# A change to a kernel

A Trainium2 kernel in raw Bass. Each change is traced through the code before it is run; then its result is given, and at the end why.

## The inputs

From the reference program:

~~~python
D_MODEL = 1024
BATCH = 1
SEQ = 512
DEPTH = 2
CHUNK = 64
N_MIXERS = 2
POOL_WINDOWS = (2, 4, 8, 16)
N_POOL_GROUPS = len(POOL_WINDOWS)
POOL_GROUP_DIM = D_MODEL // N_POOL_GROUPS
CONV_WIDTH = 3
D_FF = ((8 * D_MODEL // 3 + 255) // 256) * 256
N_SUB = 3
N_MOD = 3
RMS_EPS = 1e-6
N_POOL_LAYERS = (DEPTH + 1) // 2
N_CONV_LAYERS = DEPTH // 2
DEPTH_2 = 1
D_MIX = D_MODEL
SB_HEADS = 8
SB_HEAD_DIM = 64
D_SB = SB_HEADS * SB_HEAD_DIM
D_RG = D_MIX - D_SB
RG_BLOCKS = 8
RG_BLOCK_DIM = D_RG // RG_BLOCKS
CONV_WIDTH_2 = 4
RG_C = 8.0
D_IN_PROJ = 3 * D_SB + 2 * D_RG
Q_BLOCK = 128
PEER_HEADS = 8
PEER_N_KEYS = 128
PEER_N_EXPERTS = PEER_N_KEYS * PEER_N_KEYS
PEER_D_KEY = 256
PEER_HALF = PEER_D_KEY // 2
PEER_TOPK = 16
TOKEN_CHUNK = 128
EPS = 1e-6
_drawn_inputs = setup_inputs
def setup_inputs(seed=0):
    out = dict(first_inputs(seed))
    for name, value in second_inputs(seed + 1).items():
        if name != "x":
            out[name + "_2"] = value
    return out
def setup_inputs(seed=0):
    import zlib
    import numpy as np
    out = dict(_drawn_inputs(seed))
    spreads = {}
    factors = {'q_norm_2': 5.19,
     'k_norm_2': 5.398,
     'rg_b_a_2': 32.041,
     'rg_b_x_2': 8.0,
     'out_norm_sb_2': 9.241,
     'out_norm_rg_2': 9.088,
     'norm_ffn_2': 9.897}
    for name, (base, spread) in spreads.items():
        noise = np.random.default_rng([zlib.crc32(name.encode()), seed]).standard_normal(out[name].shape)
        drawn = base * np.exp(spread * noise) if base else spread * noise
        out[name] = __import__('jax').numpy.asarray(drawn.astype(out[name].dtype))
    for name, factor in factors.items():
        out[name] = (out[name] * factor).astype(out[name].dtype)
    return out
~~~

## The kernel

This version passes the check below. Parts that the changes do not touch are left out, as marked.

~~~python
import concourse.bass as bass
from concourse import mybir
import numpy as np
F32 = mybir.dt.float32
F32R = mybir.dt.float32r
BF16 = mybir.dt.bfloat16
U32 = mybir.dt.uint32
ALU = mybir.AluOpType
ACT = mybir.ActivationFunctionType
AXX = mybir.AxisListType.X
P = 128
T = 512
D = 1024
KT = D // P
FF = 2816
FT = FF // P
# ... lines 17 to 30 left out
NORM_TILES = (8, 8, 8, 8, 8, 8, 8, 8, 0, 0, 8)
ALL_NORMS = (0, 1, 2, 3, 4, 5, 6, 7, 10)
SQ_NORMS = (0, 1, 2, 3, 4, 5, 6, 10)
SPLIT_NORMS = (0, 2, 3, 4, 5, 7, 10)
# ... lines 35 to 51 stand in the diff
N_GROUPS = _at
SMALL = {}
_at = 0
for _name, _n in (("ada_b", 18 * KT), ("norm_g", 6 * KT), ("pool_scale", KT),
# ... lines 56 to 61 left out
for _name, _n in (("norm_mix", KT), ("q_gain", 1), ("k_gain", 1), ("conv_w2", 16), ("conv_b2", 4),
                  ("b_a", 4), ("b_x", 4), ("lam", 4), ("out_gain", KT), ("norm_ffn", KT),
                  ("zero2", KT), ("eps2", 1)):
# ... lines 65 to 67 left out
HEADS = 8
# ... lines 69 to 72 left out
CT = 4
N_PLAIN = 5
BLK, MASK, MEAN_H, IDENT, IOTA = range(N_PLAIN)
TRI, ONES, IDENT_R, FAR = range(4)
AB_COLS = 768
AB_OFF = {1: (0, 384), 3: (384, 512), 2: (512, 768)}
PH = 8
HP = 2 * PH
NK = 128
TOP = 16
# ... lines 83 to 103 left out
UNITS = []
for _h in range(0, HEADS, 2):
    UNITS += [("outer", ((_h, 1, 0), (_h, 3, 384))), ("outer", ((_h + 1, 1, 0), (_h + 1, 3, 384))),
              ("middle", ((_h, 2, 0), (_h + 1, 2, 256))),
# ... lines 108 to 114 stand in the diff
    return c if i is None else i * m + c
def tiles_before(norms, n):
    return sum(NORM_TILES[m] for m in norms if m < n)
def scaled_before(n):
    return KT * XS_NORMS.index(n)
def build(nc, stream, ada, c_rows, smalls, consts, bands_in, smalls2, consts2, keys, u_rows, xin, out):
    KB = 1024
    def place(name, kib, shape, dt):
        return nc.alloc_sbuf_tensor_at(name, shape, dt, offset=base + int(kib * KB))
# ... lines 124 to 161 left out
    gain_sq = place("gain_sq", 98.28125, [P, KT], F32)
    sqsum_g = place("sqsum_g", 123.5, [P, T], F32)
    final_std = place("final_std", 200, [P, T], F32)
    shifts = place("shifts", 98.875, [P, KT, 2], F32R)
# ... lines 166 to 171 stand in the diff
    q_scaled = place("q_scaled", 196, [P, 2, T], F32)
    bands_raw = place("bands_raw", 88, [P, 4, 2 * BAND], F32)
    bands = place("bands", 187.5, [P, 4, 2 * BAND], F32R)
    wide_hi = place("wide_hi", 195.5, [P, KT, P], F32R)
# ... lines 176 to 186 left out
    q_hi = place("q_hi", 100, [P, CT, T], F32R)
    q_lo = place("q_lo", 108, [P, CT, T], F32R)
    k_hi = place("k_hi", 116, [P, CT, T], F32R)
    k_lo = place("k_lo", 124, [P, CT, T], F32R)
# ... lines 191 to 208 left out
    ab_hi = [place(f"ab_hi{a}", at_kb, [P, 2, AB_COLS], F32R) for a, at_kb in enumerate((80, 88))]
    ab_hi_first = place("ab_hi_first", 148, [P, 2, AB_COLS], F32R)
    ab_lo = [place(f"ab_lo{a}", at_kb, [P, 2, AB_COLS], F32R) for a, at_kb in enumerate((168, 174))]
# ... lines 212 to 219 left out
    sq_plain = place("sq_plain", 203.25, [P, N_PLAIN, P], F32)
# ... lines 221 to 262 left out
    we = [place(f"we{s}", at_kb, [P, 2, TD], F32R) for s, at_kb in enumerate((190, 193, 196, 164))]
# ... lines 264 to 269 left out
    psum = [nc.alloc_psum_tensor(f"bank{b}", [P, T], F32) for b in range(8)]
    sems = {}
    def sem(name):
        if name not in sems:
            sems[name] = nc.alloc_semaphore(name)
        return sems[name]
# ... lines 276 to 278 left out
    lo_ready = sem("lo_ready")
# ... lines 280 to 288 left out
    shift_hi_ready = sem("shift_hi_ready")
    shifts_ready = sem("shifts_ready")
    shift_turned = sem("shift_turned")
    pair_scaled = sem("pair_scaled")
# ... lines 293 to 298 stand in the diff
    hhi_ready = sem("hhi_ready")
    h_ready = sem("h_ready")
    silu_ready = sem("silu_ready")
    u_mul = sem("u_mul")
# ... lines 303 to 349 left out
    gelu_ready = sem("gelu_ready")
    rg_done = sem("rg_done")
    vhi_ready = sem("vhi_ready")
    v_ready = sem("v_ready")
    v_done = sem("v_done")
    z_ready = sem("z_ready")
# ... lines 356 to 361 left out
    w32_ready = sem("w32_ready")
    w_ready = sem("w_ready")
    pv_done = sem("pv_done")
    o_ready = sem("o_ready")
# ... lines 366 to 406 left out
    def S2(name, k=0, n=1):
        return small2[:, SMALL2[name] + k:SMALL2[name] + k + n]
# ... lines 409 to 429 left out
    with nc.Block() as block:
        @block.sync
        def _(sp):
            sp.dma_start(small[:, :], smalls).then_inc(const_landed, 16)
            sp.dma_start(mean_d[:, :], consts[:, 0:P]).then_inc(const_landed, 16)
            def load(c, i, m):
                s = c % R
                if c >= R:
                    sp.wait_ge(lo_ready, at(c - R + 1, i, m))
# ... lines 439 to 458 left out
        def _(pool):
            def lo(c, i, m):
                s = c % R
                pool.wait_ge(hi_ready, at(c + 1, i, m))
                pool.tensor_tensor(wlo[:, s, :, :], raw[:, s, :, :], whi[:, s, :, :].bitcast(F32),
                                   ALU.subtract).then_inc(lo_ready, 1)
# ... lines 465 to 474 left out
            pool.wait_ge(rstd_ready, ALL_NORMS.index(7) + 1)
# ... lines 476 to 500 left out
        def _(act):
            def hi(c, i=None, m=0):
# ... lines 503 to 508 left out
                act.activation(whi[:, s, :, :], raw[:, s, :, :], ACT.Copy).then_inc(hi_ready, 1)
# ... lines 510 to 515 left out
            def square(n, k, src=x, t0=0):
# ... lines 517 to 523 left out
                act.activation(sq[:, k % 2, :], src[:, t0 + k, :], ACT.Square).then_inc(sq_ready, 1)
            def scaled_high(n, k):
# ... lines 526 to 530 left out
                act.activation(xs_hi[n][:, k, :], x[:, k, :], ACT.Copy, scale=scale_of(n, k)).then_inc(xs_hi_ready, 1)
            def norm(n, h_out, src=x, t0=0, squared=0, ahead=None):
# ... lines 533 to 536 left out
                act.wait_ge(ms_ready if n else sq_used, ALL_NORMS.index(n) if n else KT)
                act.activation(std[:, :], psum[7][:, :], ACT.Sqrt, bias=S("eps") if n < 7 else S2("eps2")).then_inc(std_ready, 1)
# ... lines 539 to 544 left out
            def h_high(n, k):
                act.activation(hhi[:, k, :], plain(n)[:, k, :], ACT.Identity, bias=shift_of(n, k)).then_inc(hhi_ready, 1)
            def ffn(q):
                g0 = SEG[f"ffn{q}_in"][0]
                it0 = ADA_AT.get(q)
                def tile(j, i, units=False):
# ... lines 551 to 558 left out
                    if q and t == FT * q:
                        act.wait_ge(pair_scaled, 2 * DEFERRED.index(SUB_NORM[q]) + 1)
                        act.activation(silu[:, 0, :], u32[:, 1, :], ACT.Silu, bias=turned_shift[:, 0:1]).then_inc(silu_ready, 1)
# ... lines 562 to 564 left out
                    act.activation(uhi[:, j, :] if i is None else uhi[:, bass.ds(i * BODY + j, 1), :].rearrange("p a t -> p (a t)"), u32[:, j % 2, :], ACT.Copy).then_inc(uhi_ready, 1)
# ... lines 566 to 575 left out
                if q == 3:
                    act.wait_ge(mod_ready, 18)
                    act.dma_start(small2[:, :], smalls2).then_inc(const2_landed, 16)
                    act.dma_start(sq_plain[:, :, :], consts2[:, 0:N_PLAIN, :]).then_inc(const2_landed, 16)
                    act.dma_start(round_raw[:, :], consts2[:, N_PLAIN:, :].rearrange("p a n -> p (a n)")).then_inc(const2_landed, 16)
                    act.wait_ge(const2_landed, 48)
                    act.activation(sq_round[:, :, :].rearrange("p a n -> p (a n)"), round_raw[:, :], ACT.Copy).then_inc(const2_ready, 1)
# ... lines 583 to 585 left out
                for half in range(2):
                    c = g1 + half * (FT // 2) + LOOK
                    hi(c)
                    if q == 0:
# ... lines 590 to 593 left out
                        else:
                            act.wait_ge(const_landed, 64)
                            act.wait_ge(u_ready, FT)
                            act.activation(bands[:, :, :], bands_raw[:, :, :], ACT.Copy).then_inc(bands_hi, 1)
# ... lines 598 to 620 left out
            for half in range(2):
                act.activation(wide_out[:, half * T:(half + 1) * T], psum[6 + half][:, :], ACT.Copy).then_inc(wide_copied, 1)
            act.wait_ge(ms_ready, ALL_NORMS.index(1))
            act.activation(tok_std[:, :], psum[3][:, 0:2 * TT], ACT.Sqrt, bias=S("eps")).then_inc(std_ready, 1)
            hi(SEG["pool"][0] + LOOK)
            for half in range(2):
                for tt in range(TT):
                    act.wait_ge(pool_z, TT * half + tt + 1)
                    act.activation(z_hi[:, tt, half * T:(half + 1) * T], z32[:, tt, :], ACT.Copy).then_inc(pool_hi, 1)
# ... lines 630 to 637 left out
            def conv_tile(j, i):
# ... lines 639 to 644 left out
                if j == 0:
                    act.wait_ge(pair_scaled, 2 * DEFERRED.index(4) + 1)
                    act.activation(cgate[:, 0, :], cv[:, 1, :], ACT.Identity, bias=turned_shift[:, 0:1]).then_inc(cgate_ready, 1)
                else:
                    act.activation(cgate[:, j % 2, :], psum[3 * (j % 2)][:, :], ACT.Copy).then_inc(cgate_ready, 1)
# ... lines 650 to 652 left out
                act.activation(yhi[:, j, :], y32[:, j % 2, :], ACT.Copy).then_inc(yhi_ready, 1)
# ... lines 654 to 666 left out
            act.wait_ge(ms_ready, ALL_NORMS.index(7))
            act.activation(std[:, :], psum[6][:, :], ACT.Sqrt, bias=S("eps_sq")).then_inc(std_ready, 1)
            act.activation(final_std[:, :], psum[7][:, :], ACT.Sqrt, bias=S("eps")).then_inc(std_ready, 1)
# ... lines 670 to 674 left out
            def q_std(t):
# ... lines 676 to 678 left out
                act.activation(qstd[:, :], psum[6 + t % 2][:, :], ACT.Sqrt, bias=S2("eps2")).then_inc(qstd_ready, 1)
            def q_round(t):
                act.wait_ge(qn_ready, t + 1)
                dst = q_hi if t < CT else k_hi
                act.activation(dst[:, t % CT, :], qn[:, t % 2, :], ACT.Copy).then_inc(qhi_ready, 1)
            def round_xc(c):
                act.wait_ge(xc_ready, c + 1)
                act.activation(xc_hi[:, c, :], xc[:, c, :], ACT.Copy).then_inc(xc_hi_ready, 1)
            for t in range(2 * CT):
# ... lines 688 to 691 left out
                else:
                    act.wait_ge(pair_scaled, 2 * DEFERRED.index(7) + t + 1)
                act.activation(qsq[:, t % 2, :], psum[QK_BANK[t]][:, :] if t >= 2 else q_scaled[:, t, :], ACT.Square).then_inc(qsq_ready, 1)
# ... lines 695 to 700 left out
            for c in range(CT):
# ... lines 702 to 709 left out
                act.activation(xpad[:, c % 2, 8:8 + T], psum[XR_BANK[c]][:, :], ACT.Copy).then_inc(xpad_ready, 1)
# ... lines 711 to 719 left out
            def sigmoids(c):
# ... lines 721 to 725 left out
                act.activation(r_gate[:, c, :], psum[b][:, :], ACT.Sigmoid, bias=S2("b_a", c)).then_inc(gates_ready, 1)
                act.activation(i_gate[:, c, :], psum[b + 1][:, :], ACT.Sigmoid, bias=S2("b_x", c)).then_inc(gates_ready, 1)
# ... lines 728 to 738 left out
            for c in range(CT):
                act.wait_ge(a_ready, c + 1)
                act.activation(r_gate[:, c, :], a_dec[:, c, :], ACT.Square).then_inc(a_ready, 1)
            hi(v0 + 2)
            for c in range(CT):
                act.wait_ge(rg_neg, c + 1)
                act.activation(r_gate[:, c, :], tanh_a[:, c, :], ACT.Sqrt, scale=-1.0).then_inc(rg_root, 1)
            hi(v0 + 3)
            for c in range(CT):
                act.wait_ge(pe_groups, gr_group(c) + 1)
                act.activation(gelu_out[:, c, :], psum[GR_BANK[c]][:, :], ACT.Gelu_apprx_tanh).then_inc(gelu_ready, 1)
            act.wait_ge(q_ready, 2 * CT)
            def round_values(st):
                if st < CT - 1:
                    act.wait_ge(v_done, st + 1)
                else:
                    act.wait_ge(pe_groups, v0 + CT)
                act.activation(v_hi[:, st, :], psum[V_BANK[st]][:, :], ACT.Copy).then_inc(vhi_ready, 1)
            act.preload_act_table_set("natural_log_exp_and_others")
            steps = [0]
            def weights(u):
# ... lines 760 to 762 left out
                act.activation(w32[:, u % 2, :], psum[Z_BANK[u % ZN]][:, :], ACT.Exp).then_inc(w32_ready, 1)
            def square_out(j):
                k = OUT_ORDER[j]
                if k < CT:
# ... lines 767 to 779 stand in the diff
                if u >= 2:
                    act.wait_ge(l_ready, u - 1)
                for src, func, kw in ((psum[Z_BANK[u % ZN]][:, :], ACT.Abs, {}), (sp[:, u % 2, :], ACT.Exp, {"scale": -1.0}),
                                      (sp[:, u % 2, :], ACT.Ln, {"bias": one_col[:, :]})):
                    act.activation(sp[:, u % 2, :], src, func, **kw).then_inc(lnx_step, 1)
                    steps[0] += 1
                    if func == ACT.Abs and u >= LAG:
# ... lines 787 to 805 stand in the diff
            for c in range(KT):
                if c:
                    hi(g0 + c + LOOK)
                    square(10, c - 1)
# ... lines 810 to 813 left out
            for t in range(HP):
# ... lines 815 to 818 left out
                if t >= 2:
# ... lines 820 to 822 left out
                    act.activation(qt32[:, t % 2, :], psum[QUERY_BANK[t % 4]][:, :], ACT.Copy).then_inc(query_copied, 1)
                if t == 1:
                    act.wait_ge(h_turned, 1)
                    for half in range(2):
                        act.activation(h_row[:, half * T:(half + 1) * T], psum[6 + half][:, :], ACT.Copy).then_inc(h_row_ready, 1)
# ... lines 828 to 841 left out
            def columns_run(m0, n):
                if m0 == 0:
                    for m in range(4):
                        column(m, None)
                    m0, n = 4, n - 4
                with act.Fori(0, n // 4) as i:
                    for m in range(m0, m0 + 4):
                        column(m, i)
            def weigh(c):
# ... lines 851 to 854 left out
                for k in range(TC):
                    ins = act.activation(hot_w[:, s, k, :], hot_m[:, s, k, :], ACT.Copy, scale=pick_w[:, TC * c + k:TC * c + k + 1])
                ins.then_inc(weights_ready, 1)
            def take_rows(c):
                act.wait_ge(hot_used, c + 1)
                for half in range(2):
                    k = TC * (c % CHUNKS) + 4 * half
                    act.activation(spread[:, :, k:k + 4],
                                   psum[2 * (c % 2) + half][:, :].rearrange("p (m t) -> p m t", t=4), ACT.Copy).then_inc(spread_ready, 1)
# ... lines 864 to 869 left out
            for j in range(DT):
# ... lines 871 to 882 left out
                for k in range(GAPS[j] - 4 * (j == DT - 1)):
                    for p in (2 * k, 2 * k + 1):
                        if j < DT - 1 and p < PIECES:
                            rows = slice(PIECE * p, PIECE * p + PIECE)
# ... lines 887 to 902 left out
            def out_step(m, i=None):
# ... lines 904 to 910 left out
                act.activation(we[m % WSLOTS][:, 0, :], we32[:, m % 2, :], ACT.Copy).then_inc(we_hi_ready, 1)
# ... lines 912 to 931 left out
            for half in range(2):
                act.activation(y[:, 0, half * T:(half + 1) * T], psum[half][:, :], ACT.Copy).then_inc(y0_ready, 1)
# ... lines 934 to 938 left out
            for tt in range(1, TT):
                act.wait_ge(y_sums, tt)
                act.activation(y[:, tt, T:D], psum[2 * tt + 1][:, :], ACT.Copy).then_inc(y_right, 1)
        @block.vector
        def _(dve):
# ... lines 944 to 950 left out
            def ada_finish(it, i=None, m=0):
                dve.wait_ge(ada_used, at(KT * (it + 1), i, KT * m))
                cols = mod[:, it * KT:(it + 1) * KT] if i is None else mod[:, bass.ds(i * KT + it * KT, KT)]
                bias = S("ada_b", it * KT, KT) if i is None else small[:, bass.ds(i * KT + (SMALL["ada_b"] + it * KT), KT)]
                dve.tensor_tensor(cols, ada_dot[:, :], bias, ALU.add).then_inc(mod_ready, 1)
# ... lines 956 to 984 left out
            def inverse_root(n):
                dve.wait_ge(std_ready, ALL_NORMS.index(n) + 1)
                dve.reciprocal(rstd[:, :], std[:, :]).then_inc(rstd_ready, 1)
                dve.wait_ge(rstd_ready, ALL_NORMS.index(n) + 1)
            def split_shift(n):
                shift = mod[:, 3 * n * KT:(3 * n + 1) * KT]
                dve.tensor_copy(shifts[:, :, 0], shift).then_inc(shift_hi_ready, 1)
                dve.wait_ge(shift_hi_ready, DEFERRED.index(n) + 1)
# ... lines 993 to 997 left out
            def scale_pair(n, to, banks, groups):
                dve.wait_ge(pe_groups, groups)
                if n < 6:
                    halves = psum[6][:, 0:4].rearrange("p (g a) -> p a g", a=2)
                    dve.tensor_copy(turned_shift[:, :], halves[:, 1, :]).then_inc(shift_turned, 1)
                    dve.wait_ge(shift_turned, 2 * DEFERRED.index(n) + 1)
                    dve.tensor_tensor(turned_shift[:, :], turned_shift[:, :], halves[:, 0, :], ALU.add).then_inc(shift_turned, 1)
                    dve.wait_ge(shift_turned, 2 * DEFERRED.index(n) + 2)
# ... lines 1006 to 1045 left out
            def ffn(q):
# ... lines 1047 to 1049 left out
                def tile(j, i):
                    g = g0 + 2 * j
                    t = FT * q + j
                    if q and t == FT * q:
                        dve.wait_ge(uhi_ready, t)
                        scale_pair(n, (u32[:, 1, :], u32[:, 0, :]), (4, 5), g + 2)
                        dve.wait_ge(pair_scaled, 2 * DEFERRED.index(n) + 2)
# ... lines 1057 to 1161 left out
            dve.wait_ge(std_ready, ALL_NORMS.index(1) + 1)
            dve.reciprocal(tok_rstd[:, :], tok_std[:, :]).then_inc(rstd_ready, 1)
            dve.wait_ge(rstd_ready, ALL_NORMS.index(1) + 1)
# ... lines 1165 to 1198 left out
            dve.wait_ge(pair_scaled, 2 * DEFERRED.index(4) + 2)
# ... lines 1200 to 1233 left out
            dve.wait_ge(std_ready, ALL_NORMS.index(6) + 1)
            dve.reciprocal(rstd[:, :], std[:, :]).then_inc(rstd_ready, 1)
            dve.wait_ge(rstd_ready, ALL_NORMS.index(6) + 1)
            norm_rest(7, rooted=True)
            scale_pair(7, (q_scaled[:, 0, :], q_scaled[:, 1, :]), (4, 5), SEG["qk"][0] + 2)
            dve.wait_ge(pair_scaled, 2 * DEFERRED.index(7) + 2)
            dve.wait_ge(std_ready, ALL_NORMS.index(7) + 1)
            dve.reciprocal(final_std[:, :], final_std[:, :]).then_inc(rstd_ready, 1)
            dve.memset(xpad[:, :, 0:8], 0.0).then_inc(setup_done, 1)
            def q_low(t):
                dve.wait_ge(qhi_ready, t + 1)
                a, b = (q_hi, q_lo) if t < CT else (k_hi, k_lo)
                dve.tensor_tensor(b[:, t % CT, :], qn[:, t % 2, :], a[:, t % CT, :].bitcast(F32), ALU.subtract).then_inc(q_ready, 1)
            for t in range(2 * CT):
# ... lines 1248 to 1254 left out
                gain = dk(5)[:, 0:1] if t < CT else S2("k_gain")
# ... lines 1256 to 1265 left out
            for c in range(CT):
                dve.wait_ge(xpad_ready, c + 1)
                row = xpad[:, c % 2, :]
                xchained(dve.tensor_scalar(cx[:, 0, :], row[:, 8:8 + T], S2("conv_w2", 3 * CT + c), S2("conv_b2", c), ALU.mult, ALU.add))
                xchained(dve.scalar_tensor_tensor(cx[:, 1, :], row[:, 7:7 + T], S2("conv_w2", 2 * CT + c), cx[:, 0, :], ALU.mult, ALU.add))
                xchained(dve.scalar_tensor_tensor(cx[:, 0, :], row[:, 6:6 + T], S2("conv_w2", CT + c), cx[:, 1, :], ALU.mult, ALU.add))
                dve.scalar_tensor_tensor(xc[:, c, :], row[:, 5:5 + T], S2("conv_w2", c), cx[:, 0, :], ALU.mult, ALU.add).then_inc(xc_ready, 1)
# ... lines 1273 to 1286 left out
            def rg_times_gelu(c):
                dve.wait_ge(gelu_ready, c + 1)
                dve.wait_ge(rg_done, c + 1)
                dve.tensor_tensor(o[:, CT + c, :], o[:, CT + c, :], gelu_out[:, c, :], ALU.mult).then_inc(rg_out, 1)
            def values_low(st):
                dve.wait_ge(rg_done, st + 1)
                dve.wait_ge(vhi_ready, st + 1)
                dve.tensor_tensor(v_lo[:, st, :], psum[V_BANK[st]][:, :], v_hi[:, st, :].bitcast(F32), ALU.subtract).then_inc(v_ready, 1)
            def take_o(h):
# ... lines 1296 to 1301 stand in the diff
                    dve.wait_ge(pv_done, u - 1)
# ... lines 1303 to 1316 stand in the diff
                    hi, lo = (z[:, h % 2, 0:T] for z in (highs_of(h), ab_lo[a]))
                elif kind == "middle":
                    buf = buf.rearrange("p (a n) -> p a n", a=2)
                    hi, lo = (z[:, :, T:AB_COLS] for z in (highs_of(h), ab_lo[a]))
                else:
                    hi, lo = (z[:, h % 2, :] for z in (whole_hi, whole_lo))
                if kind == "whole":
                    if h >= 2:
                        dve.wait_ge(expo_ready, LAST_OF_HEAD[h - 2] + 1)
                elif h >= 4:
                    dve.wait_ge(expo_ready, LAST_OF_HEAD[h // 2 * 2 - 3] + 1)
# ... lines 1328 to 1333 left out
                if u in OUT_LOW_AT:
                    c = SEG["mix_out"][0] + OUT_LOW_AT[u]
                    dve.wait_ge(hi_ready, c + 1)
                    dve.tensor_tensor(wlo[:, c % R, :, :], raw[:, c % R, :, :], whi[:, c % R, :, :].bitcast(F32),
                                      ALU.subtract).then_inc(lo_ready, 1)
            def out_low(j):
                k = OUT_ORDER[j]
                dve.wait_ge(xs_hi_ready, scaled_before(8) + j + 1)
# ... lines 1342 to 1351 stand in the diff
            out_low(KT - 1)
            for r, half in enumerate((1, 0)):
                dve.wait_ge(out_std_ready, r + 1)
                dve.reciprocal(out_rstd[half][:, :], out_std[:, half, :]).then_inc(mix_step, 1)
            dve.wait_ge(mix_step, 2)
            g0 = SEG["mix_out"][0]
            for g in range(KT):
                sb, rg = psum[SB_BANK[g % 4]][:, :], psum[RG_BANK[g % 4]][:, :]
# ... lines 1360 to 1377 left out
            dve.wait_ge(pair_scaled, 2 * (DEFERRED.index(10) - 1) + 2)
            dve.tensor_copy(iota_b[:, :], sq_plain[:, IOTA, :]).then_inc(iota_ready, 1)
# ... lines 1380 to 1419 left out
            for z, (a0, a1, n) in enumerate(PAIRS):
                sel(dve.tensor_scalar(row_at[:, a0:a1], iota_b[:, a0:a1], float(n), float(PAIR_AT[z] - a0 * n), ALU.mult, ALU.add))
            up = SEG["up"][0]
            def lo(c, i=None, m=0):
                s = c % R
                dve.wait_ge(hi_ready, at(c + 1, i, m))
                dve.tensor_tensor(wlo[:, s, :, :], raw[:, s, :, :], whi[:, s, :, :].bitcast(F32), ALU.subtract).then_inc(lo_ready, 1)
# ... lines 1427 to 1442 left out
            def take_turned(j):
                cols = slice(j * P, (j + 1) * P)
# ... lines 1445 to 1447 left out
            def best_pairs(tt):
# ... lines 1449 to 1480 left out
                for half in range(2):
                    marks, values = (iota_b[:, 0:TOP], top_b[:, :, 1, tt, :]) if half else (row_at[:, :], row_step[:, :, tt, :])
# ... lines 1483 to 1511 left out
            dve.wait_ge(lo_ready, up + LOOK + LEAD_AT[TT])
# ... lines 1513 to 1581 left out
        def _(pe):
# ... lines 1583 to 1586 left out
            def row_group(bank, c, i=None, m=0, hi=None, lo=None, first=None, ready=h_ready):
                hi = hhi if hi is None else hi
                lo = hlo if lo is None else lo
                pe.wait_ge(lo_ready, at(c + 1, i, m))
# ... lines 1591 to 1595 left out
            def first_pair(banks, c, first):
                pe.wait_ge(lo_ready, c + 2)
# ... lines 1598 to 1612 left out
            def deferred_pair(n, banks, c):
# ... lines 1614 to 1619 left out
                pe.wait_ge(lo_ready, c + 2)
                pe.wait_ge(x_ready, KT * (min(n, 8) - 1 - (n == 7)) + (7 if n in (5, 10) else 4))
                if shifted:
                    pe.wait_ge(shifts_ready, DEFERRED.index(n) + 1)
# ... lines 1624 to 1646 left out
            def ffn(q, h_first):
# ... lines 1648 to 1667 left out
                def out_group(half, f, i):
                    c = g1 + half * (FT // 2) + f
                    pe.wait_ge(lo_ready, at(c + 1, i, 4))
                    pe.wait_ge(u_ready, at(FT * q + 2 * f + 2, i, 8))
                    last = i is None and f == FT // 2 - 1
# ... lines 1673 to 1713 left out
            pe.wait_ge(lo_ready, pool0 + 2)
# ... lines 1715 to 1720 left out
            for half in range(2):
                pe.wait_ge(xs_hi_ready, scaled_before(1) + 4 * half + 4)
                pe.wait_ge(xs_ready, scaled_before(1) + 4 * half + 4)
                for tt in range(TT):
                    if half == 0 and tt == 2:
                        pe.wait_ge(wide_copied, 2)
                        pe.wait_ge(sq_used, tiles_before(SQ_NORMS, 1) + KT)
                        for m in range(TT):
                            mm = pe.matmul(psum[3][:, 2 * m:2 * m + 2], sqsum[:, P * m:P * m + P], mean_d[:, 0:2], start=True, stop=True,
                                           skip_group_check=True)
                        mm.then_inc(ms_ready, 1)
                    if half and tt == 3:
                        pe.wait_ge(std_ready, ALL_NORMS.index(1) + 1)
# ... lines 1734 to 1737 left out
            for half in range(2):
                pe.wait_ge(pool_ready, TT * half + TT)
                for k in range(4 * half, 4 * half + 4):
                    g, w = k // 2, 2 << (k // 2)
                    out, cols = psum[(k + 4) % KT], slice(P * k, P * k + P)
                    for part in (z_hi, z_lo):
                        first = part is z_hi
                        for tt in range(TT):
                            n = min(BAND, T - P * tt)
                            at_col = 0 if tt == 0 else BAND
                            mm = pe.matmul(out[:, P * tt:P * tt + n], part[:, tt, cols], bands[:, g, at_col:at_col + n],
                                           start=first and tt == 0, stop=not first and tt == TT - 1, skip_group_check=True)
                        if first and g:
                            pe.matmul(out[:, 0:w], z_hi[:, 0, cols], corner_lo[:, CORNER[w]:CORNER[w] + w], start=False, stop=False, skip_group_check=True)
# ... lines 1752 to 1769 left out
            def q_mean(t):
# ... lines 1771 to 1773 left out
                pe.matmul(psum[6 + t % 2][:, :], sq_plain[:, BLK, :], qsq[:, t % 2, :], start=True, stop=True).then_inc(qms_ready, 1)
            deferred_pair(7, psum[4:6], g0)
            first_pair(psum[2:4], g0 + 2, 5 * KT)
            for t in range(4, 2 * CT):
                if t < 6:
                    pe.wait_ge(pair_scaled, 2 * DEFERRED.index(7) + t - 3)
# ... lines 1780 to 1801 left out
            pe.wait_ge(lo_ready, c0 + 1)
# ... lines 1803 to 1807 left out
            gelu_branch(2)
            gelu_branch(3)
            g0 = SEG["v"][0]
            def values(st):
# ... lines 1812 to 1818 stand in the diff
                        pe.wait_ge(lo_ready, g0 + k // 2 + 1)
                    rh, rl = (w[:, s, 4 * a:4 * a + 4, :].rearrange("p b n -> p (b n)") for w in (whi, wlo))
                    pe.matmul(out, hhi[:, k, cols], rh, start=k == 0, stop=False)
                    pe.matmul(out, hlo[:, k, cols], rh, start=False, stop=False)
                    mm = pe.matmul(out, hhi[:, k, cols], rl, start=False, stop=k == KT - 1)
                    if st == CT - 1 and a:
# ... lines 1825 to 1851 stand in the diff
                                   start=False, stop=False, skip_group_check=True)
                return mm
            def softplus(h, j):
                if j == 0:
                    return whole_hi[:, h % 2, :], whole_lo[:, h % 2, :]
                first, last = AB_OFF[j]
                return highs_of(h)[:, h % 2, first:last], ab_lo[h // 2 % 2][:, h % 2, first:last]
            def exponent(u):
                pe.wait_ge(l_ready, lows_for(u))
                for h, i, off in UNITS[u][1]:
                    for j in range(i, CT):
                        out = psum[Z_BANK[u % ZN]][:, off + P * (j - i):off + T - P * i]
                        for part in softplus(h, j):
                            mm = pe.matmul(out, sq_round[:, TRI if j == i else ONES, :], part,
                                           start=False, stop=j == CT - 1, skip_group_check=True)
                mm.then_inc(expo_ready, 1)
            def weighted(u):
                kind, parts = UNITS[u]
# ... lines 1870 to 1875 stand in the diff
                    n = T - P * i
                    out = psum[4 + h % 2][:, P * i:T]
                    fc = slice(P * (h // 2), P * (h // 2) + P)
                    cols = slice(off, off + n)
                    pe.matmul(out, v_hi[:, i, fc], w_hi[:, u % 2, cols], start=kind == "outer" and p == 0, stop=False, skip_group_check=True)
                    pe.matmul(out, v_hi[:, i, fc], w_lo[:, u % 2, cols], start=False, stop=False, skip_group_check=True)
                    mm = pe.matmul(out, v_lo[:, i, fc], w_hi[:, u % 2, cols], start=False, stop=kind == "whole", skip_group_check=True)
                mm.then_inc(pv_done, 1)
# ... lines 1884 to 1894 stand in the diff
                for j in range(CT * half, CT * half + CT):
                    k = OUT_ORDER[j]
                    if g == 0:
                        pe.wait_ge(xs_hi_ready, scaled_before(8) + j + 1)
                    pe.matmul(bank, whi[:, s, k, :], xs_hi[8][:, k, :], start=j % CT == 0, stop=False)
                    pe.matmul(bank, wlo[:, s, k, :], xs_hi[8][:, k, :], start=False, stop=False)
            def out_rest(bank, g, half):
                for j in range(CT * half, CT * half + CT):
                    k = OUT_ORDER[j]
                    if g == 0:
                        pe.wait_ge(xs_ready, scaled_before(8) + j + 1)
                    mm = pe.matmul(bank, whi[:, (m0 + g) % R, k, :], xs_lo[8][:, k, :], start=False, stop=j % CT == CT - 1)
                return mm
            def rg_part(g):
                out_high(psum[RG_BANK[g % 4]][:, :], g, 0)
                out_rest(psum[RG_BANK[g % 4]][:, :], g, 0)
            def sb_part(g):
# ... lines 1912 to 1956 stand in the diff
                    pe.wait_ge(query_copied, t - 1)
                    pe.wait_ge(top_step, 5 * TT * (t - 1))
                else:
                    pe.wait_ge(pair_scaled, 2 * (DEFERRED.index(10) - 1) + t + 1)
                queries = qt32 if t >= 2 else q_scaled
                for tt in range(TT):
                    cols = slice(tt * P, (tt + 1) * P)
# ... lines 1964 to 1971 left out
            for k in range(KT):
                part = psum[6 + k // 4][:, (k % 4) * P:(k % 4 + 1) * P]
                pe.matmul(part, hhi[:, k, 0:P], sq_round[:, IDENT_R, :], start=k % 4 == 0, stop=False, skip_group_check=True)
                mm = pe.matmul(part, hlo[:, k, 0:P], sq_round[:, IDENT_R, :], start=False, stop=k % 4 == 3, skip_group_check=True)
            mm.then_inc(h_turned, 1)
            for t in range(4, HP):
                if t < 6:
                    pe.wait_ge(pair_scaled, 2 * (DEFERRED.index(10) - 1) + t - 3)
# ... lines 1980 to 1984 left out
            def column(m, i):
                if m >= 4:
                    pe.wait_ge(gelu_done, at(m - 3, i, 4))
                elif m == 2:
                    pe.wait_ge(h_row_ready, 2)
                row_group(psum[4 + m % 4][:, 0:TD], up + m, i, 4, hi=hhi[:, :, P:T], lo=hlo[:, :, P:T])
            def columns_run(m0, n):
                if m0 == 0:
# ... lines 1993 to 1996 left out
                    m0, n = 4, n - 4
                with pe.Fori(0, n // 4) as i:
                    for m in range(m0, m0 + 4):
# ... lines 2000 to 2010 left out
            for tt in range(TT):
# ... lines 2012 to 2017 left out
                for part in range(3):
                    mm = pe.matmul(psum[0][:, part * P:(part + 1) * P], chosen[:, part, :], sq_plain[:, IDENT, :], start=True, stop=True)
# ... lines 2020 to 2026 left out
            def turn_x(tt):
                for k in range(KT):
                    mm = pe.matmul(psum[2 * tt + k // 4][:, (k % 4) * P:(k % 4 + 1) * P], x_back[:, k, tt * P:(tt + 1) * P],
                                   sq_plain[:, IDENT, :], start=tt == 0 and k % 4 == 0, stop=tt == 0 and k % 4 == 3, skip_group_check=True)
                if tt == 0:
                    mm.then_inc(x_turned, 1)
            def out_rows(m, i=None):
                c = down + m
                pe.wait_ge(lo_ready, at(c + 1, i, 4))
                pe.wait_ge(we_ready, at(m + 1, i, 4))
                last = m == NK - 1
                for tt in range(1, TT):
                    if m == 0 and tt == 2:
                        pe.wait_ge(gelu_done, NK)
                    toks = slice((tt - 1) * P, tt * P)
                    for half in range(2):
                        rh, rl = (w[:, c % R, 4 * half:4 * half + 4, :].rearrange("p b n -> p (b n)") for w in (whi, wlo))
                        bank = psum[2 * tt + half][:, :]
                        pe.matmul(bank, we[m % WSLOTS][:, 0, toks], rh, start=m == 0, stop=False, skip_group_check=True)
                        pe.matmul(bank, we[m % WSLOTS][:, 1, toks], rh, start=False, stop=False, skip_group_check=True)
                        mm = pe.matmul(bank, we[m % WSLOTS][:, 0, toks], rl, start=False, stop=last, skip_group_check=True)
                    if last:
# ... lines 2049 to 2146 left out
~~~

## The check

Each version is built for the chip and then run in the instruction-level simulator with its race detector on. The run must end, and the outputs must be finite and agree with the reference within bounds. A version can fail by a data race, a semaphore race, a deadlock, NaN or inf, wrong values, a read of memory that it has not written, or a refusal by the build. The simulator fills memory that was never written with NaN and refuses most reads of bytes that still belong to an earlier tile. The race detector takes semaphore waits and drains, with what follows from them, as order. Queue order serves between TensorE's matmuls and transposes, except in the row-tile case below; on another engine it does not order a compute instruction's write after an earlier compute instruction's read, whatever the distance. It also counts as data races, when nothing orders them, two engines on one PSUM bank and 32-partition quadrant, reads included; two matmuls from different row tiles of one tiling mode into one bank and quadrant; and two Pool instructions in which different Q7 cores both read or both write the same 16 partitions, the cores being counted from each operand's start partition. A wait on an engine's compute instruction covers its earlier compute instructions. Most reads of SBUF or PSUM bytes last written under another tensor's name are refused, padding included.

## Change 1, to the kernel above

~~~diff
--- before.py
+++ after.py
@@ -35,17 +35,20 @@
 XS_NORMS = (1, 2, 3, 4, 5, 7, 8, 10)
 DEFERRED = (2, 3, 4, 5, 7, 8, 10)
 OUT_ORDER = (4, 5, 6, 7, 0, 1, 2, 3)
-OUT_AT = {5: 4, 7: 5, 9: 6, 10: 7, 13: 0, 17: 1}
+SQUARE_AT = {2: 0, 3: 1, 4: 2, 5: 3, 11: 4, 16: 5}
+SCALE_AT = {7: 0, 8: 1, 9: 2, 10: 3, 11: 4, 16: 5}
+ADD_AT = 17
 LAG = 4
-Z_BANK = (2, 3, 0, 1, 6)
-V_BANK = (4, 5, 4, 5)
-VALUES_AT = {1: 0, 2: 1, 3: 2, 5: 3}
-OUT_HIGH_AT = {6: 0, 8: 1, 10: 2}
-OUT_LOW_AT = {8: 0, 11: 1, 14: 2}
+Z_BANK = (2, 3, 0, 1, 6, 7)
+V_BANK = (4, 5, 4, 4)
+MEAN_BANK = 5
+HIGH_VALUES_AT = {2: 0, 3: 1, 5: 2, 7: 3}
+LOW_VALUES_AT = {2: 0, 3: 1, 5: 2}
+OUT_HIGH_AT = {9: 0, 11: 1, 13: 2}
+OUT_LOW_AT = {11: 0, 14: 1, 16: 2}
 ZN = len(Z_BANK)
-MEAN_COPY_AT = 13
-RG_BANK = (2, 3, 6, 5)
-SB_BANK = (0, 1, 4, 7)
+RG_BANK = (0, 1, 6, 5)
+SB_BANK = (2, 3, 4, 7)
 DECAY_STEPS = 21
 CORNER = {4: 0, 8: 4, 16: 12}
 BAND = P + 16
@@ -108,7 +111,7 @@
               ("whole", ((_h, 0, 0),)), ("whole", ((_h + 1, 0, 0),))]
 PAIR = 5
 LAST_OF_HEAD = {_h: PAIR * (_h // 2) + 3 + _h % 2 for _h in range(HEADS)}
-TAKE_AT = {LAST_OF_HEAD[_h] + LAG + 2: _h for _h in range(HEADS)}
+TAKE_AT = {PAIR * _t + PAIR + LAG: _t for _t in range(CT)}
 def lows_for(u):
     return PAIR * (u // PAIR) + max(u % PAIR, 2) + 1
 def at(c, i, m):
@@ -166,6 +169,7 @@
     turned_shift = place("turned_shift", 98.5625, [P, 2], F32)
     mean_kept = place("mean_kept", 86, [P, T], F32)
     out_sq = place("out_sq", 200, [P, T], F32)
+    out_sq_next = place("out_sq_next", 94, [P, T], F32)
     out_std = place("out_std", 99.5, [P, 2, T], F32)
     out_rstd = [place("out_rstd0", 200, [P, T], F32), place("out_rstd1", 105.5, [P, T], F32)]
     out_part = place("out_part", 196, [P, 2, T], F32)
@@ -293,6 +297,8 @@
     pool_banks = sem("pool_banks")
     out_sq_ready = sem("out_sq_ready")
     out_sq_used = sem("out_sq_used")
+    out_sq_added = sem("out_sq_added")
+    mean_copied = sem("mean_copied")
     out_std_ready = sem("out_std_ready")
     mix_step = sem("mix_step")
     xn_ready = sem("xn_ready")
@@ -767,13 +773,20 @@
                     act.wait_ge(o_ready, 2 * k + 2)
                 else:
                     act.wait_ge(rg_out, k - CT + 1)
-                if j:
+                if 0 < j <= CT:
                     act.wait_ge(out_sq_used, j)
-                act.activation(out_sq[:, :], o[:, k, :], ACT.Square).then_inc(out_sq_ready, 1)
+                elif j > CT + 1:
+                    act.wait_ge(out_sq_added, j - CT - 1)
+                act.activation(out_sq[:, :] if j <= CT else out_sq_next[:, :], o[:, k, :], ACT.Square).then_inc(out_sq_ready, 1)
+            def scale_out(j):
+                k = OUT_ORDER[j]
                 act.activation(xs_hi[8][:, k, :], o[:, k, :], ACT.Copy, scale=scale_of(8, k)).then_inc(xs_hi_ready, 1)
             for u in range(len(UNITS)):
-                if u in VALUES_AT:
-                    round_values(VALUES_AT[u])
+                if u in HIGH_VALUES_AT:
+                    round_values(HIGH_VALUES_AT[u])
+                    if HIGH_VALUES_AT[u] == CT - 1:
+                        act.wait_ge(out_sq_used, CT)
+                        act.activation(mean_kept[:, :], psum[MEAN_BANK][:, :], ACT.Copy).then_inc(mean_copied, 1)
                 if u in OUT_HIGH_AT:
                     hi(SEG["mix_out"][0] + OUT_HIGH_AT[u])
                 act.wait_ge(z_ready, u + 1)
@@ -787,19 +800,20 @@
                         weights(u - LAG)
                     if func != ACT.Ln:
                         act.wait_ge(lnx_step, steps[0])
-                if u == MEAN_COPY_AT:
-                    act.wait_ge(out_sq_used, CT)
-                    act.activation(mean_kept[:, :], psum[7][:, :], ACT.Copy)
-                if u in OUT_AT:
-                    square_out(OUT_ORDER.index(OUT_AT[u]))
+                if u in SQUARE_AT:
+                    square_out(SQUARE_AT[u])
+                if u in SCALE_AT:
+                    scale_out(SCALE_AT[u])
             for u in range(len(UNITS) - LAG, len(UNITS)):
                 weights(u)
                 if u == len(UNITS) - 3:
                     square_out(KT - 2)
+                    scale_out(KT - 2)
             square_out(KT - 1)
+            scale_out(KT - 1)
             for half in (1, 0):
-                act.wait_ge(out_sq_used, CT if half else KT)
-                act.activation(out_std[:, half, :], mean_kept[:, :] if half else psum[7][:, :], ACT.Sqrt, bias=S2("eps2")).then_inc(out_std_ready, 1)
+                act.wait_ge(out_sq_used, CT if half else CT + 2)
+                act.activation(out_std[:, half, :], mean_kept[:, :] if half else psum[MEAN_BANK][:, :], ACT.Sqrt, bias=S2("eps2")).then_inc(out_std_ready, 1)
             act.dma_start(key32[:, :, :], keys).then_inc(keys_landed, 16)
             hi(SEG["mix_out"][0] + LOOK)
             g0 = SEG["mix_out"][0]
@@ -1296,6 +1310,11 @@
                 dve.wait_ge(pv_done, LAST_OF_HEAD[h] + 1)
                 rows = slice(64 * (h % 2), 64 * (h % 2) + 64)
                 dve.tensor_copy(o[rows, h // 2, :], psum[4 + h % 2][rows, :]).then_inc(o_ready, 1)
+            def add_out_square(n):
+                dve.wait_ge(out_sq_ready, CT + 1 + n)
+                if n > 1:
+                    dve.wait_ge(out_sq_added, n - 1)
+                dve.tensor_tensor(out_sq[:, :], out_sq[:, :], out_sq_next[:, :], ALU.add).then_inc(out_sq_added, 1)
             def round_weights(u):
                 dve.wait_ge(w32_ready, u + 1)
                 if u >= 2:
@@ -1303,14 +1322,19 @@
                 dve.tensor_copy(w_hi[:, u % 2, :], w32[:, u % 2, :]).then_inc(whi_ready, 1)
             for u, (kind, parts) in enumerate(UNITS):
                 buf, h = sp[:, u % 2, :], parts[0][0]
-                if u in VALUES_AT:
-                    values_low(VALUES_AT[u])
-                if u in TAKE_AT:
-                    take_o(TAKE_AT[u])
+                if u in LOW_VALUES_AT:
+                    values_low(LOW_VALUES_AT[u])
                 if u >= LAG:
                     round_weights(u - LAG)
+                if u in TAKE_AT:
+                    take_o(2 * TAKE_AT[u])
+                    take_o(2 * TAKE_AT[u] + 1)
+                if u == ADD_AT:
+                    add_out_square(1)
                 dve.wait_ge(lnx_step, 3 * (u + 1))
                 dve.scalar_tensor_tensor(buf, psum[Z_BANK[u % ZN]][:, :], 0.0, buf, ALU.max, ALU.add).then_inc(sp_ready, 1)
+                if u == PAIR:
+                    values_low(CT - 1)
                 dve.wait_ge(sp_ready, 2 * u + 1)
                 a = h // 2 % 2
                 if kind == "outer":
@@ -1342,10 +1366,13 @@
                 dve.scalar_tensor_tensor(xs_lo[8][:, k, :], o[:, k, :], scale_of(8, k), xs_hi[8][:, k, :].bitcast(F32),
                                          ALU.mult, ALU.subtract).then_inc(xs_ready, 1)
             for u in range(len(UNITS), len(UNITS) + LAG + 3):
-                if u in TAKE_AT:
-                    take_o(TAKE_AT[u])
                 if u < len(UNITS) + LAG:
                     round_weights(u - LAG)
+                if u == len(UNITS) + LAG - 1:
+                    add_out_square(2)
+                if u in TAKE_AT:
+                    take_o(2 * TAKE_AT[u])
+                    take_o(2 * TAKE_AT[u] + 1)
                 for j in {len(UNITS): (0, 1), len(UNITS) + 1: (2, 3), len(UNITS) + 2: (4, 5)}.get(u, ()):
                     out_low(j)
             out_low(KT - 2)
@@ -1812,7 +1839,7 @@
                 cols = slice(st * P, st * P + P)
                 out = psum[V_BANK[st]][:, :]
                 if st >= 2:
-                    pe.wait_ge(v_ready, st - 1)
+                    pe.wait_ge(v_ready, (1, 3)[st - 2])
                 for k in range(KT):
                     s, a = (g0 + k // 2) % R, k % 2
                     if st == 0 and a == 0:
@@ -1825,27 +1852,30 @@
                         mm.then_inc(pe_groups, 1)
                 if st < CT - 1:
                     mm.then_inc(v_done, 1)
-            def scores(u):
+            def scores(*units):
+                u = units[-1]
                 if u >= ZN:
                     pe.wait_ge(w32_ready, u - ZN + 1)
                 elif u >= 2:
-                    pe.wait_ge(gelu_ready, 3 if u == 4 else 2)
-                bank = psum[Z_BANK[u % ZN]]
-                for p, (h, i, off) in enumerate(UNITS[u][1]):
-                    r, t = slice(64 * (h % 2), 64 * (h % 2) + 64), h // 2
-                    out = bank[:, off:off + T - P * i]
-                    kc, qc = slice(P * i, P * i + P), slice(P * i, T)
-                    if p == 1 and UNITS[u][0] == "middle":
+                    pe.wait_ge(gelu_ready, CT if u == 5 else 3 if u == 4 else 2)
+                middle = UNITS[u][0] == "middle"
+                for p in range(len(UNITS[u][1])):
+                    if p == 1 and middle:
                         pe.wait_ge(half_scored, u // PAIR + 1)
-                    pe.matmul(out, k_hi[r, t, kc], q_hi[r, t, qc], start=p == 0, stop=False, skip_group_check=True)
-                    pe.matmul(out, k_hi[r, t, kc], q_lo[r, t, qc], start=False, stop=False, skip_group_check=True)
-                    mm = pe.matmul(out, k_lo[r, t, kc], q_hi[r, t, qc], start=False, stop=False, skip_group_check=True)
-                    if p == 0 and UNITS[u][0] == "middle":
+                    for n, (kz, qz) in enumerate(((k_hi, q_hi), (k_hi, q_lo), (k_lo, q_hi))):
+                        for m in units:
+                            h, i, off = UNITS[m][1][p]
+                            r, t = slice(64 * (h % 2), 64 * (h % 2) + 64), h // 2
+                            mm = pe.matmul(psum[Z_BANK[m % ZN]][:, off:off + T - P * i], kz[r, t, P * i:P * i + P], qz[r, t, P * i:T],
+                                           start=p == 0 and n == 0, stop=False, skip_group_check=True)
+                    if p == 0 and middle:
                         mm.then_inc(half_scored, 1)
-                        far_diagonal(bank, UNITS[u][1])
-                if UNITS[u][0] != "middle":
-                    mm = far_diagonal(bank, UNITS[u][1])
-                mm.then_inc(z_ready, 1)
+                        far_diagonal(psum[Z_BANK[u % ZN]], UNITS[u][1])
+                if middle:
+                    mm.then_inc(z_ready, 1)
+                else:
+                    for m in units:
+                        far_diagonal(psum[Z_BANK[m % ZN]], UNITS[m][1]).then_inc(z_ready, 1)
             def far_diagonal(bank, parts):
                 for _, _, off in parts:
                     mm = pe.matmul(bank[:, off:off + P], sq_round[:, IDENT_R, :], sq_round[:, FAR, :],
@@ -1870,6 +1900,8 @@
                 pe.wait_ge(w_ready, u + 1)
                 if u == 0:
                     pe.wait_ge(v_ready, CT)
+                elif u == 1:
+                    pe.wait_ge(mean_copied, 1)
                 if kind == "outer" and parts[0][0] >= 2:
                     pe.wait_ge(o_ready, parts[0][0] - 1)
                 for p, (h, i, off) in enumerate(parts):
@@ -1884,11 +1916,16 @@
             pe.wait_ge(q_ready, 2 * CT)
             pe.wait_ge(const2_ready, 1)
             pe.wait_ge(gates_ready, 2 * CT)
-            def sum_out(j):
+            def rg_mean(j):
                 pe.wait_ge(out_sq_ready, j + 1)
                 if j == 0:
-                    pe.wait_ge(gelu_ready, CT)
-                pe.matmul(psum[7][:, :], sq_plain[:, MEAN_H, :], out_sq[:, :], start=j % CT == 0, stop=j % CT == CT - 1).then_inc(out_sq_used, 1)
+                    pe.wait_ge(v_ready, 2)
+                pe.matmul(psum[MEAN_BANK][:, :], sq_plain[:, MEAN_H, :], out_sq[:, :], start=j == 0, stop=j == CT - 1).then_inc(out_sq_used, 1)
+            def sb_mean():
+                pe.wait_ge(out_sq_added, 2)
+                pe.matmul(psum[MEAN_BANK][:, :], sq_plain[:, MEAN_H, :], out_sq[:, :], start=True, stop=False).then_inc(out_sq_used, 1)
+                pe.wait_ge(out_sq_ready, KT)
+                pe.matmul(psum[MEAN_BANK][:, :], sq_plain[:, MEAN_H, :], out_sq_next[:, :], start=False, stop=True).then_inc(out_sq_used, 1)
             m0 = SEG["mix_out"][0]
             def out_high(bank, g, half):
                 s = (m0 + g) % R
@@ -1912,45 +1949,78 @@
                 out_high(psum[SB_BANK[g % 4]][:, :], g, 1)
                 out_rest(psum[SB_BANK[g % 4]][:, :], g, 1).then_inc(pe_groups, 1)
             last = len(UNITS)
-            for u in range(CT):
-                scores(u)
-                if u == CT - 1:
-                    exponent(0)
-                    scores(CT)
-                values(u)
-            for u in range(LAG + 1, len(UNITS) + LAG + 1):
-                if u < len(UNITS):
-                    scores(u)
-                if u < len(UNITS) + LAG:
-                    exponent(u - LAG)
-                if u >= LAG + 1:
-                    weighted(u - LAG - 1)
-                if u - 2 in OUT_AT:
-                    sum_out(OUT_ORDER.index(OUT_AT[u - 2]))
-                if u in (last + 1, last + 2):
-                    g = u - last - 1
-                    pe.wait_ge(lo_ready, m0 + g + 1)
-                    pe.wait_ge(w32_ready, last - ZN + g + 1)
-                    out_high(psum[RG_BANK[g]][:, :], g, 0)
-                if u == last + LAG - 1:
-                    for g in range(2):
-                        out_rest(psum[RG_BANK[g]][:, :], g, 0)
-                    sum_out(KT - 2)
+            def rg_high(g):
+                pe.wait_ge(lo_ready, m0 + g + 1)
+                pe.wait_ge(w32_ready, last - ZN + g + 1)
+                out_high(psum[RG_BANK[g]][:, :], g, 0)
+            scores(0, 1)
+            values(0)
+            scores(2)
+            values(1)
+            scores(3, 4)
+            exponent(0)
+            exponent(1)
+            rg_mean(0)
+            values(2)
+            scores(5, 6)
+            rg_mean(1)
+            exponent(2)
+            rg_mean(2)
+            values(3)
+            rg_mean(3)
+            scores(7)
+            exponent(3)
+            weighted(0)
+            weighted(1)
+            exponent(4)
+            weighted(2)
+            scores(8, 9)
+            exponent(5)
+            exponent(6)
+            weighted(3)
+            weighted(4)
+            for t in range(2, CT):
+                u = PAIR * t
+                scores(u, u + 1)
+                exponent(u - 3)
+                exponent(u - 2)
+                scores(u + 2)
+                weighted(u - 5)
+                weighted(u - 4)
+                exponent(u - 1)
+                weighted(u - 3)
+                scores(u + 3, u + 4)
+                exponent(u)
+                exponent(u + 1)
+                weighted(u - 2)
+                weighted(u - 1)
+            exponent(last - 3)
+            exponent(last - 2)
+            rg_high(0)
+            weighted(last - 5)
+            weighted(last - 4)
+            exponent(last - 1)
+            rg_high(1)
+            weighted(last - 3)
+            for g in range(2):
+                out_rest(psum[RG_BANK[g]][:, :], g, 0)
+            weighted(last - 2)
             pe.wait_ge(lo_ready, m0 + 3)
+            out_high(psum[RG_BANK[2]][:, :], 2, 0)
+            weighted(last - 1)
+            out_rest(psum[RG_BANK[2]][:, :], 2, 0)
+            pe.wait_ge(o_ready, HEADS)
+            sb_mean()
             pe.wait_ge(w32_ready, last)
-            rg_part(2)
-            sum_out(KT - 1)
-            sb_part(0)
-            sb_part(1)
-            pe.wait_ge(o_ready, HEADS)
-            sb_part(2)
+            for g in range(3):
+                sb_part(g)
             for g in range(3, KT):
                 pe.wait_ge(lo_ready, m0 + g + 1)
-                if g > 3:
+                if g == 3:
+                    pe.wait_ge(out_std_ready, 2)
+                else:
                     pe.wait_ge(x_ready, 7 * KT + g - 3)
                 rg_part(g)
-                if g == 3:
-                    pe.wait_ge(out_std_ready, 2)
                 sb_part(g)
             def keyed_scores(t):
                 if t >= 2:
~~~

### Trace

**Step 1. Inventory, in diff order.**
- Constants: squares, scales and one add get schedules. Z_BANK grows to six banks with 7. V_BANK[3] moves 5→4, MEAN_BANK is 5, and the RG/SB banks swap.
- TAKE_AT becomes {9:0, 14:1, 19:2, 24:3}, taking heads in pairs.
- New buffer `out_sq_next` at 94 KiB; new semaphores `out_sq_added`, `mean_copied`.
- ACT: `square_out` uses two buffers, `scale_out` is split off, and the mean copy moves to u=7 from bank 5. `out_std` half 0 waits for CT+2.
- DVE: `add_out_square`, `values_low(3)` inside u=5, `take_o` after `round_weights`.
- PE: `values(3)` waits v_ready 3. `scores` takes two units, `rg_mean`/`sb_mean` replace `sum_out`, `weighted(1)` waits for `mean_copied`, and the order is written out by hand.

**Step 2. Space at 94 KiB.** `ab_hi[1]` is 2·768·4 = 6144 B, covering 88–94; `out_sq_next` covers 94–96. `bands_raw` ends before 94. Other placements are left out. The first write is at ACT u=16 and the last read precedes out_sq_used 6, so no printed tensor collides.

**Step 3. Z banks.** Units 0..5 use 2,3,0,1,6,7; unit u reuses the bank of u-6. `scores(5,6)` takes the `u >= ZN` branch and waits w32_ready 1, not gelu_ready. Is bank 7 free? `weights(0)` follows all gelus on ACT, and a wait on a compute instruction covers the earlier compute instructions of that engine, so yes. `scores(18,19)` waits 14: units 12 and 13 are out of banks 2 and 3. `scores(8,9)` waits 4, `scores(13,14)` waits 9 and `scores(15,16)` waits 11; each equals the last unit minus 5. Exact.

**Step 4. Row tiles in paired scores.** Heads h and h+1 use rows 0–63 and 64–127. Do they meet in one bank? They write `psum[Z_BANK[m % ZN]]`, different banks. The middle unit puts both heads in one bank, and its p=1 still waits `half_scored`. `start` is set only on the first matmul of each bank, so the second part and the far diagonal accumulate or overwrite as the has_written rule of the Trainium skill's PSUM page gives.

**Step 5. Banks 4 and 5.**
- `values(1)` fills 5. ACT reads it, then DVE (v_ready 2). `rg_mean(0)` waits `v_ready, 2`.
- `values(2)` in 4 waits v_ready 1; `values(3)` in 4 waits `(1, 3)[1]` = 3, after `values_low(2)`.
- `weighted(0)` starts bank 4 after v_ready 4. `weighted(1)` starts bank 5 after `mean_copied`, which itself waited out_sq_used 4.
- `weighted(5)` needs o_ready 1 and `weighted(6)` needs 2, the reads of the same banks.
- `sb_mean` enters bank 5 after o_ready 8.
- ACT's Sqrt read of 5 precedes `rg_part(3)`, which now waits out_std_ready 2 first. No gap.

**Step 6. Early deadlock trace.** ACT u=2 ends with square 0, needing rg_out 1. The calls of `rg_times_gelu` are left out. ACT u=3 ends waiting out_sq_used 1. PE reaches `rg_mean(0)` after exponents 0 and 1 (l_ready 3, DVE u=2) and v_ready 2 (DVE at the start of u=3, from ACT at the start of u=3): reachable. ACT u=4 ends waiting used 2: PE passes `values(2)` and `scores(5,6)`, which needs w32_ready 1, issued inside ACT u=4. ACT u=5 ends waiting used 3: `exponent(2)` needs l_ready 3. All reachable.

**Step 7. DVE u=5.** `values_low(3)` waits vhi_ready 4, given at the start of ACT u=7. Can ACT get there? At u=6 it needs l_ready 5 (DVE u=4 done), z_ready 7 and expo_ready 3: yes. Then pe_groups needs `values(3)`, which needs v_ready 3 from the start of DVE u=5: yes. The mean copy needs `rg_mean(3)`, with square 3 at ACT u=5: yes. ACT's l_ready 6 at u=7 comes after vhi_ready 4 has been raised. No cycle.

**Step 8. Middle trips.** PE `weighted(2)` needs w_ready 3: `round_weights(2)` at DVE u=6 waits pv_done 1, and `weighted(0)` stands earlier on PE. `scores(8,9)` needs w32_ready 4, made in ACT u=7 after z_ready 8. `weighted(4)` needs w32_ready 5, from ACT u=8. DVE u=9 takes heads 0 and 1 with pv_done 4 and 5. ACT u=11 square 4 needs o_ready 2.
For t=2: `exponent(9)` needs l_ready 10. `scores(13,14)` needs w32_ready 9 from ACT u=12, whose z_ready 13 is already issued. DVE u=14 waits expo_ready 10, which PE has passed. For t=3, `scores(18,19)` needs 14 from ACT u=17, which needs z_ready 18 and expo_ready 14, both earlier.

**Step 9. Tail.** `rg_high(0)` enters bank 0: its last unit is 14, w32_ready 15. `rg_high(1)`: bank 1, unit 15, wait 16. Bank 6 had unit 16, covered because `weighted(18)` requires w_ready 19. `weighted(15)` needs o_ready 5, from DVE u=19. `out_rest` for g=0,1 needs xs_ready for j=0..3, given at DVE u=20 and 21 before anything waits on `weighted(18)`. DVE u=23 rounds unit 19 with pv_done 18, and u=24 takes heads 6 and 7. Each group g keeps the same set of two banks as before the swap, so later users of those banks meet the same groups.

**Step 10. The sum of squares.** Squares 0..4 go to `out_sq`, the fifth after out_sq_used 4. Square 5 goes to `out_sq_next`; add 1 waits out_sq_ready 6. Square 6 waits added 1; add 2 waits ready 7. Square 7 waits added 2. `sb_mean` sums out_sq (4+5+6) and out_sq_next (7), waiting added 2 and ready 8. Does square 7 wait on `sb_mean`? No, on o_ready 8, which DVE u=24 raises, and on added 2. out_sq_used reaches 6 = CT+2. `out_rstd[0]` shares 200 KiB with out_sq but is written only after out_std_ready 2.

**Step 11. Remaining items.** `mean_kept` is written at ACT u=7 and read by ACT much later, with intervening `lnx_step` waits on later ACT instructions ordering it. `scale_out` runs for j=0..7 in order, so the xs_hi_ready counts hold. DVE low rounds 11/14/16 follow ACT highs 9/11/13. `add_out_square` is a plain fp32 SBUF add. `out_std` over q_hi's bytes follows `weights(19)`, hence all scores.

**Step 12. Weighing.** No fault appears in the printed lines. The riskiest new access is the RG mean in bank 5 between `values(1)` and `weighted(1)`, closed by `pe.wait_ge(v_ready, 2)` and `pe.wait_ge(mean_copied, 1)`. The remaining risk is the unseen place of `rg_times_gelu` against square 0 at u=2, and the unseen tenants of 94–96 KiB. The forecast is a pass.

Verdict before the run: it passes the check (chance of passing: 80 in 100).

### Result

The version passed the check. It also gave the right result on a Trainium2 chip.

## Why change 1 passed

A near version deadlocked:

~~~text
DeadlockException: Deadlock detected!
simulate(): machine quiescent with 49 timeline(s) still parked — deadlock:
  core 0 I-17718: parked on SemWait { wait: SyncWait { sync_type: semaphore, id: 197, ant_name: Some("l_ready"), wait_mode: sem_ge_imm, wait_value: Some(18), wait_reg: None }, receive_overhead_ns: 29 }
  core 0 I-17737
~~~

From that version to this one:

~~~diff
--- before.py
+++ after.py
@@ -1312,5 +1312,5 @@
                 dve.tensor_copy(o[rows, h // 2, :], psum[4 + h % 2][rows, :]).then_inc(o_ready, 1)
             def add_out_square(n):
-                dve.wait_ge(out_sq_ready, CT + 2 + n)
+                dve.wait_ge(out_sq_ready, CT + 1 + n)
                 if n > 1:
                     dve.wait_ge(out_sq_added, n - 1)
~~~

The place most easily broken is the first sum of squares. `if u == ADD_AT:` puts `add_out_square(1)` on DVE at u=17, ahead of that unit's `sp_ready` and of `l_ready` 18. It may therefore wait only for a square that ACT makes without `l_ready` 18.

`dve.wait_ge(out_sq_ready, CT + 1 + n)` asks for 6 at n=1. `SQUARE_AT` issues squares 0 to 5 by u=16, and square 5 needs only `o_ready` 4, raised at DVE u=14.

The near version's `CT + 2 + n` asks for 7. The seventh square is `square_out(KT - 2)`, which stands after ACT's unit loop. ACT at u=19 waits `l_ready` 18, which DVE at u=17 has not raised: a cycle. The message shows that wait: `l_ready`, value 18. It names no engine. ACT at u=19 and PE at `exponent(15)`, where `lows_for(15)` is 18, both fit, and likely both are parked.

At n=2 the right line asks for 7. The near one would ask for 8, yet square 7 waits `out_sq_added` 2, a second cycle (not run separately).

The deciding rule comes from the code: an in-order queue stuck at a wait cannot raise what its supplier needs.

The trace in hindsight. The forecast was right. Step 10 decided it: "add 1 waits out_sq_ready 6", fed by square 5. Recounted, that is 4+1+1, and the second add's 7 and `out_sq_used` 6 hold too. It did not place the add at DVE u=17 against square 5 at ACT u=16, nor note that square 6 lies beyond the loop, so the deadlock risk there was closed only by count. Step 12 ranked bank 5 above it. 

Step 6 rested on the left-out calls of `rg_times_gelu`, and step 2 on unseen tenants of 94 to 96 KiB. The pass settles both doubts for the simulator, and the correct chip result agrees.

To carry over. When a change puts a cross-engine wait inside a software-pipelined loop, recount its value and find where the other engine makes that increment. It must come before any wait on what the stalled iteration itself would raise.
